# A change to a kernel

A Trainium2 kernel in raw Bass. Each change is traced through the code before it is run; then its result is given, and at the end why.

## The inputs

From the reference program:

~~~python
D_MODEL = 1024
BATCH = 1
SEQ = 512
DEPTH = 1
CHUNK = 64
Q_BLOCK = 128
NORM_EPS = 1e-6
MLA_HEADS = 8
MLA_Q_RANK = 384
MLA_KV_RANK = 256
MLA_NOPE = 64
MLA_ROPE = 32
MLA_QK_DIM = MLA_NOPE + MLA_ROPE
MLA_V = 64
ROPE_THETA = 10000.0
FOX_HEADS = 8
FOX_HEAD_DIM = 64
FOX_WIDTH = FOX_HEADS * FOX_HEAD_DIM
SSM_HEADS = 16
SSM_HEAD_DIM = 64
SSM_INNER = SSM_HEADS * SSM_HEAD_DIM
SSM_GROUPS = 2
SSM_STATE = 128
SSM_CONV = 4
SSM_XBC = SSM_INNER + 2 * SSM_GROUPS * SSM_STATE
D_FF = 2816
FFN_CONV = 3
N_BRANCH = 3
MLA_OUT = MLA_HEADS * MLA_V
MLA_IN = MLA_Q_RANK + MLA_KV_RANK + MLA_ROPE
FOX_IN = 3 * FOX_WIDTH + FOX_HEADS
SSM_IN = SSM_INNER + SSM_XBC + SSM_HEADS
GATE_IN = N_BRANCH * D_MODEL
D_IN = MLA_IN + FOX_IN + SSM_IN + GATE_IN
PLE_DIM = 256
BRANCH_WIDTH = D_MODEL // 2
N_BRANCH_2 = 4
SG_BLOCK = 128
SG_GROUPS = 4
SG_WIDTH = BRANCH_WIDTH
GLA_HEADS = 4
GLA_DK = 64
GLA_DV = BRANCH_WIDTH // GLA_HEADS
GLA_RANK = 16
GLA_TAU = 16.0
ATT_HEADS = 8
ATT_BAND = 9
def setup_inputs(seed=0):
    out = dict(first_inputs(seed))
    for name, value in second_inputs(seed + 1).items():
        if name != "x":
            out[name + "_2"] = value
    return out
def setup_inputs(seed=0):
    import zlib
    import numpy as np
    out = dict(_drawn_inputs(seed))
    spreads = {}
    factors = {'norm_mix_g': 3.041,
     'b_gate': 8.0,
     'mla_q_norm_g': 8.0,
     'mla_kv_norm_g': 8.0,
     'mla_q_gain': 8.0,
     'mla_k_gain': 8.0,
     'fox_q_gain': 8.0,
     'fox_k_gain': 8.0,
     'ssm_conv_b': 22.78,
     'ssm_D': 180.979,
     'ssm_norm_g': 20.242,
     'norm_ffn_g': 3.566,
     'ffn_conv_b': 7.219,
     'sg_ln_g_2': 42.073,
     'sg_ln_b_2': 172.765,
     'gla_b_a_2': 5.881,
     'gla_norm_g_2': 37.459,
     'conv_dw_b_2': 19.132,
     'conv_ln_g_2': 145.233,
     'conv_ln_b_2': 200.0,
     'b_gate_2': 29.6,
     'norm3_g_2': 200.0,
     'b_ple_gate_2': 200.0,
     'norm1_g_2': 2.783,
     'sg_b_2': 29.363,
     'gla_w_a2_2': 3.502,
     'att_rel_bias_2': 24.466,
     'norm2_g_2': 8.0,
     'p_2': 8.0,
     'w_ple_gate_2': 8.0,
     'w_ple_2': 8.0}
    for name, (base, spread) in spreads.items():
        noise = np.random.default_rng([zlib.crc32(name.encode()), seed]).standard_normal(out[name].shape)
        drawn = base * np.exp(spread * noise) if base else spread * noise
        out[name] = __import__('jax').numpy.asarray(drawn.astype(out[name].dtype))
    for name, factor in factors.items():
        out[name] = (out[name] * factor).astype(out[name].dtype)
    return out
~~~

## The kernel

This version passes the check below. Parts that the changes do not touch are left out, as marked.

~~~python
from contextlib import ExitStack
import numpy as np
import concourse.bass as bass
from concourse import mybir
F32 = mybir.dt.float32
F32R = mybir.dt.float32r
I32 = mybir.dt.int32
ALU = mybir.AluOpType
ACT = mybir.ActivationFunctionType
AX = mybir.AxisListType.X
P = 128
EPS = 1e-6
# ... lines 13 to 16 left out
def build(nc, A, out):
    S, DM = A["x"].shape[1:]
    NT = S // P
    KT = DM // P
# ... lines 21 to 23 left out
    HEADS = 8
    HD = 64
    SH = A["ssm_D"].shape[1]
# ... lines 27 to 50 left out
    with ExitStack() as ctx:
        def sb(name, shape, dt=F32):
            return ctx.enter_context(nc.sbuf_tensor(name, shape, dt))
        def sem(name):
            return ctx.enter_context(nc.semaphore(name))
# ... lines 56 to 76 left out
        par = sb("par", [P, 6 * P])
        rows = sb("rows", [P, 6, P])
        ident = sb("ident", [P, P])
        ones = sb("ones", [P, P])
        mask = sb("mask", [P, S])
        tri = sb("tri", [P, P])
        stat = sb("stat", [P, 64])
# ... lines 84 to 94 left out
        hb = sb("hb", [P, 8])
# ... lines 96 to 116 left out
        def gate_tile(tag, i, c):
            if tag == "G2" and i == 0:
                return at(18432, 4, S)[:, c, :]
            G = gate_places(tag)[0]
            return G[:, i % G.shape[1], c, :]
# ... lines 122 to 127 left out
        def at(off, *shape, area=None):
            n = int(np.prod(shape))
            v = (arena if area is None else area)[:, off:off + n]
            if len(shape) == 1:
                return v
            names = "abcd"[:len(shape)]
            return v.rearrange(f"p ({' '.join(names)}) -> p {' '.join(names)}",
                               **{c: s for c, s in zip(names, shape)})
        def bc(ap, shape):
            return ap.to_broadcast(shape)
        pe_done = sem("pe_done")
# ... lines 139 to 149 left out
        consts = sem("consts")
        rows_zero = sem("rows_zero")
        first_params_in = sem("first_params_in")
# ... lines 153 to 163 left out
        par_ready = sem("par_ready")
        ssq_ready = sem("ssq_ready")
        square_sums = sem("square_sums")
        head_sums = sem("head_sums")
# ... lines 168 to 173 stand in the diff
        cos_arg = sem("cos_arg")
        cos_done = sem("cos_done")
        rst_ready = sem("rst_ready")
        dt_ready = sem("dt_ready")
# ... lines 178 to 288 left out
        def pcol(name, k, n=1):
            return par[:, col[name] + k:col[name] + k + n]
# ... lines 291 to 295 left out
        TAPS = A["conv_dw_w_2"].shape[1]
# ... lines 297 to 300 left out
        BIAS = 14336
        GLU, CONV = 23040, 6144
        first_params = [p for p in place if p[1] < P]
        slab_of = {}
        def use(eng, name):
            eng.wait_ge(pe_done, DONE[name])
            return ps[HOME[name][0]]
        def freed(ins, name):
            ins.then_inc(bank_free[HOME[name][0]], 1)
        def taken(eng, name):
# ... lines 311 to 316 stand in the diff
        def _(pe):
            parts = [0]
            def bank(name, counted=True, pinned=None, hold=False):
                if pinned is None:
                    pinned = ring.pop(0)
                    if not hold:
                        ring.append(pinned)
                HOME[name] = (pinned, uses[pinned])
                if counted:
                    DONE[name] = len(DONE) + 1
                slab_of[name] = len(slabs) - 1
                if uses[pinned]:
                    pe.wait_ge(bank_free[pinned], uses[pinned])
                uses[pinned] += 1
                return ps[pinned]
# ... lines 332 to 338 left out
            def slab_read():
                release[-1] = (pe_done, len(DONE))
# ... lines 341 to 344 left out
            def gemm_f(name, w, kt, c0, tiles, src, n0=0, between=None):
                for c in range(tiles):
                    b = bank((name, n0 + c))
# ... lines 348 to 350 left out
                    mm.then_inc(pe_done, 1)
                    if between is not None and c == tiles // 2 - 1:
                        between()
            def gemm_t(name, w, kt, c0, n, src, half=0):
                for t in range(NT):
                    b = bank((name, t, half))
                    for k in range(kt):
                        mm = product(b[:, 0:n], src(k, t), [x[:, k, c0:c0 + n] for x in w], k == 0, k == kt - 1)
                    mm.then_inc(pe_done, 1)
            def gemm_t_long(name, full, c0, src, half=0, k0=0, kn=None, between=None):
                kn = KT if kn is None else kn
                banks = []
                starts = list(range(kn % 4 - 4 if kn % 4 else 0, kn, 4))
                for ks in starts:
                    kt = ks + 4 - max(ks, 0)
                    ks = max(ks, 0)
                    w = slab(kt, 512, full[:, k0 + ks:k0 + ks + kt, c0:c0 + 512])
                    last_slab = ks + kt == kn
                    for t in range(NT):
                        if ks == 0:
                            banks.append(bank((name, t, half), counted=False, hold=between is not None))
# ... lines 372 to 374 left out
                        if last_slab:
                            mm.then_inc(pe_done, 1)
# ... lines 377 to 381 left out
                        if between is not None and ks == 0:
                            between(t)
# ... lines 384 to 398 left out
                normed(k, 0)
                normed(k, 1)
                return HH[:, k, :], HL[:, k, :]
# ... lines 402 to 411 stand in the diff
                        normed(k, half)
                        for c in range(tiles):
                            mm = product(banks[c][:, cols], [x[:, k, c * P:(c + 1) * P] for x in w],
                                         [HH[:, k, cols], HL[:, k, cols]], k == 0, k == KT - 1)
                            if half == 1 and k == KT - 1:
                                mm.then_inc(pe_done, 1)
                                DONE[name, c] = len(DONE) + 1
            def pair(off, tiles):
                return split_at(off, tiles, S), split_at(off + tiles * S, tiles, S)
# ... lines 421 to 425 left out
            def norm_half(half):
                tag, n, _ = norm_now
                pe.wait_ge(xn_ready, NT * n + 2 * half + 2)
                for i in range(KT // 2):
                    b = bank((tag, half, i))
                    for k in (2 * i, 2 * i + 1):
                        for t in range(2):
                            tr = pe.transpose(b[:, (k % 2) * 2 * P + t * P:(k % 2) * 2 * P + (t + 1) * P],
                                              at(XN, NT, DM)[:, 2 * half + t, k * P:(k + 1) * P], ident[:, :])
                    tr.then_inc(pe_done, 1)
            def attention(tags, first, lhs, rhs, v, p, pts, ready, beside_scores=None):
                ring[:] = [b for b in ring if b != PAIR_BANK]
                steps = len(tags) * STEPS
                def turns(step):
                    tag, j, pair, t = step_of(tags, step)
                    for r in (2 * j, 2 * j + 1):
                        if turned(r) == r:
                            b, c = bank((tag, "PT", r)), 0
                        pe.wait_ge(odd_weights_ready if r % 2 else weights_ready, first + step + 1)
                        for kb in range(t + 1):
                            tr = pe.transpose(b[:, (c + kb) * P:(c + kb + 1) * P],
                                              weights(p, r)[:, kb * P:(kb + 1) * P], ident[:, :])
                        c = t + 1
                        if r == 2 * j + 1 or t >= 2:
                            tr.then_inc(pe_done, 1)
                def scores(step):
# ... lines 452 to 455 left out
                    for odd in range(2):
                        b = bank((tag, "S", 2 * j + odd))
                        pe.matmul(b[:, 0:n], lhs(tag, 2 * pair + odd, t), rhs(tag, 2 * pair + odd, n),
                                  start=True, stop=True).then_inc(pe_done, 1)
                def outputs(step):
                    tag, j, pair, t = step_of(tags, step)
                    if t == 0:
                        outs[0] = bank((tag, "O", pair), counted=False, pinned=PAIR_BANK)
# ... lines 464 to 476 left out
                for step in range(steps):
# ... lines 478 to 483 left out
                    if beside_scores is not None:
# ... lines 485 to 497 left out
            def turn_head(tag, which, h, src, d):
                b = bank((tag, which, h))
                for t in range(NT):
                    tr = pe.transpose(b[0:d, t * P:(t + 1) * P], src[:, t, h, 0:d], ident[:, :])
                tr.then_inc(pe_done, 1)
            def turn_heads(tag, which, src, d):
                for h in range(HEADS):
                    turn_head(tag, which, h, src, d)
# ... lines 506 to 518 stand in the diff
                    if i == 0:
                        pe.wait_ge(params_in, 16 * (len(place) - len(first_params)))
                        for j in range(1, NPAR):
                            b = bank(("par", j))
                            pe.transpose(b[:, 0:P], rows[:, j, :], ident[:, :]).then_inc(pe_done, 1)
# ... lines 524 to 529 left out
                b = bank("kr")
                for t in range(NT):
                    tr = pe.transpose(b[:, t * ROPE:(t + 1) * ROPE], at(1024, S)[0:ROPE, t * P:(t + 1) * P],
                                      ident[0:ROPE, 0:ROPE])
                tr.then_inc(pe_done, 1)
                b = bank("cstat")
                taken(pe, ("c", 4))
                pe.wait_ge(square_sums, 2)
                for j, k in enumerate((0, 3)):
                    for t in range(NT):
                        mm = pe.matmul(b[:, 4 * j + t:4 * j + t + 1], sq[:, k, t * P:(t + 1) * P],
                                       ones[:, 0:1], start=True, stop=True)
                mm.then_inc(pe_done, 1)
# ... lines 543 to 558 left out
                b = bank("FT")
                Fc = at(6144, S)
                for t in range(NT):
                    tr = pe.transpose(b[:, t * HEADS:(t + 1) * HEADS], Fc[0:HEADS, t * P:(t + 1) * P],
                                      ident[0:HEADS, 0:HEADS])
                tr.then_inc(pe_done, 1)
# ... lines 565 to 585 left out
            def pe_ssm():
                acc = at(21512, 3, S)
                full = A["w_in"][0].rearrange("(k p) n -> p k n", p=P)
                def turn_conv(c):
# ... lines 590 to 594 left out
                    tr.then_inc(pe_done, 1)
                SS, EB = at(19456, S), at(25088, NT, P)
# ... lines 597 to 602 left out
                tr.then_inc(pe_done, 1)
# ... lines 604 to 607 left out
                mm.then_inc(pe_done, 1)
# ... lines 609 to 621 left out
                def yturn(t):
                    for half in range(2):
# ... lines 624 to 629 left out
                        tr.then_inc(pe_done, 1)
                for t in range(NT):
# ... lines 632 to 636 left out
                    mm.then_inc(pe_done, 1)
                    def arow(q):
# ... lines 639 to 643 left out
                        mm.then_inc(pe_done, 1)
                    if t > 0:
                        taken(pe, ("up", t - 1, 1))
                        for g in range(2):
                            b = bank(("yo", t, g))
                            pe.matmul(b[:, :], BC[:, 2 + g, tok], St[:, g * 512:(g + 1) * 512],
                                      start=True, stop=True).then_inc(pe_done, 1)
                    if t < NT - 1:
                        for g in range(2):
# ... lines 653 to 655 left out
                            pe.matmul(b[:, :], Bt[:, t, g * P:(g + 1) * P], xw[:, g * 512:(g + 1) * 512],
                                      start=True, stop=True).then_inc(pe_done, 1)
# ... lines 658 to 661 left out
                    for q in range(4):
# ... lines 663 to 669 left out
                        if q % 2 == 1:
                            mm.then_inc(pe_done, 1)
# ... lines 672 to 765 left out
            def pe_gla():
# ... lines 767 to 773 left out
                for c in range(2):
                    b = bank(("la", c))
                    pe.matmul(b[:, :], wa2[0:16, c * P:(c + 1) * P], alr[0:16, :],
                              start=True, stop=True).then_inc(pe_done, 1)
# ... lines 778 to 787 left out
                for c in range(2):
# ... lines 789 to 791 left out
                    tr.then_inc(pe_done, 1)
                column_sums("cvar", at(11776, S), 2)
                kz, v = at(16384, NT, 2, 256), at(14336, NT, 512)
                def updates(c0):
                    taken(pe, ("kd", 1))
                    taken(pe, ("gv", NT - 1, 0))
                    for c in range(c0, c0 + 4):
# ... lines 799 to 803 left out
                        mm.then_inc(pe_done, 1)
# ... lines 805 to 824 left out
                def outputs(t):
# ... lines 826 to 833 left out
                    mm.then_inc(pe_done, 1)
# ... lines 835 to 843 left out
                for t in range(NT):
                    pe.wait_ge(gla_out_ready, t + 1)
                    for k in range(4):
                        tr = pe.transpose(banks[k][:, t * P:(t + 1) * P], o[:, t, k * P:(k + 1) * P], ident[:, :])
                        if t == NT - 1:
                            tr.then_inc(pe_done, 1)
            def pe_sgu():
# ... lines 851 to 856 left out
                tr.then_inc(pe_done, 1)
# ... lines 858 to 864 left out
                for g in range(4):
# ... lines 866 to 869 left out
                    mm.then_inc(pe_done, 1)
# ... lines 871 to 879 left out
            def column_sums(name, src, nth):
                b = bank(name)
                pe.wait_ge(conv_added, nth)
                pe.matmul(b[:, :], ones[:, :], src, start=True, stop=True).then_inc(pe_done, 1)
# ... lines 884 to 891 left out
            def pe_ple():
                pt, pin = pair(0, 2), at(7168, NT, 256)
                for half in range(2):
                    gemm_t_long("pg", A["w_ple_gate_2"][0].rearrange("(k p) n -> p k n", p=P), 512 * half, hnt, half,
                                between=(lambda t: norm_half(1) if t == 1 else None) if half == 0 else None)
                    if half == 0:
                        pe.wait_ge(load_in, 16 * 7)
                        for k in range(2):
                            b = bank(("pT", k))
                            for t in range(NT):
                                tr = pe.transpose(b[:, t * P:(t + 1) * P], pin[:, t, k * P:(k + 1) * P], ident[:, :])
                            tr.then_inc(pe_done, 1)
                w = slab(2, DM, A["w_ple_2"][0].rearrange("(k p) n -> p k n", p=P))
                taken(pe, ("pT", 1))
                for t in range(NT):
                    for half in range(2):
                        b = bank(("pp", t, half))
# ... lines 909 to 911 left out
                        mm.then_inc(pe_done, 1)
# ... lines 913 to 929 left out
        def _(sp):
            def parameters():
                sp.wait_ge(rows_zero, 1)
                for ap, start, n in place:
                    if start >= P:
                        sp.dma_start(rows[start % P:start % P + n, start // P, 0:ap.shape[1]], ap)\
                            .then_inc(params_in, 16)
                sp.dma_start(posi[:, :], A["positions"].rearrange("a (t p) -> p (a t)", p=P),
                              allow_slow_non_contiguous=True).then_inc(small_in, 16)
                sp.dma_start(qgr[:, :], A["mla_q_gain"][0, NOPE:DQ].partition_broadcast(P)).then_inc(small_in, 16)
                sp.dma_start(kgr[:, :], A["mla_k_gain"][0, NOPE:DQ].partition_broadcast(P)).then_inc(small_in, 16)
                sp.dma_start(drow[:, :], A["ssm_D"][0].partition_broadcast(P)).then_inc(small_in, 16)
                sp.dma_start(hb[32:32 + HEADS, 0:1], A["fox_b_f"].rearrange("l h -> h l"), allow_slow_non_contiguous=True).then_inc(small_in, 16)
# ... lines 943 to 952 stand in the diff
                    sp.wait_ge(*release[i - RING])
                dst = W[:, i % RING, 0:kt * cols].rearrange("p (k n) -> p k n", k=kt)
                c = 0
                for ap in pieces:
                    n = ap.shape[-1]
                    sp.dma_start(dst[:, :, c:c + n], ap).then_inc(slab_in[i % RING], 16)
                    c += n
            if STOP is None:
                dst = out[0].rearrange("(t p) d -> p t d", p=P)
                for t in range(NT):
                    sp.wait_ge(x_ready, NT + t + 1)
                    sp.dma_start(dst[:, t, :], X[:, t, :]).then_inc(out_done, 16)
                sp.wait_ge(out_done, 16 * NT)
        def boundary(eng, own, k):
            eng.drain().then_inc(own, 1)
            for end in (tensor_end, scalar_end, vector_end, gpsimd_end):
                if end is not own:
                    eng.wait_ge(end, k + 1)
        @block.gpsimd
        def _(pool):
            chain = [0]
            def link(ins):
                chain[0] += 1
                ins.then_inc(pool_chain, 1)
                pool.wait_ge(pool_chain, chain[0])
# ... lines 978 to 980 left out
            def pool_heads():
                causal = at(11328, S)
                use(pool, ("mla", "KT", HEADS - 1))
# ... lines 984 to 987 left out
            def pool_init():
                pool.memset(rows[:, :, :], 0.0).then_inc(rows_zero, 1)
                pool.dma_start(at(0, 320)[0:HEADS, :], A["att_rel_bias_2"][0]).then_inc(rel_in, 16)
                link(pool.memset(ident[:, :], 0.0))
                link(pool.affine_select(out=ident[:, :], in_=ident[:, :], compare_op=ALU.not_equal, fill=1.0,
                                        base=0, pattern=[[-1, P]], channel_multiplier=1))
                link(pool.memset(ones[:, :], 1.0))
# ... lines 995 to 1000 stand in the diff
                last.then_inc(consts, 1)
            def pool_ssm():
                pool.memset(at(19456, S), 0.0).then_inc(pool_zero, 1)
                pool.memset(at(20480, 2, 516)[:, :, 0:3], 0.0).then_inc(pool_zero, 1)
                xt, xw = at(12288, NT, DM), at(21504, DM)
                TS = at(19968, NT, P)
# ... lines 1007 to 1013 left out
                for t in range(NT):
                    x = xt[:, t, :]
                    if t < NT - 1:
                        if t > 0:
                            use(pool, ("up", t - 1, 1))
# ... lines 1019 to 1039 left out
            def pool_convin():
# ... lines 1041 to 1043 left out
                bias = at(BIAS, HEADS, 512)
                for h in range(HEADS):
                    src = bass.AP(rel_dram.tensor, h * 640, [[1, P], [1, 512]])
                    pool.dma_start(bias[:, h, :], src).then_inc(rel_tiles, 16)
# ... lines 1048 to 1054 left out
        def _(act):
            chain = [0]
            roots = [0]
            made = [0]
            def split(upto):
                while made[0] < min(upto + 1, len(slabs)):
                    j = made[0]
                    n = slabs[j][0] * slabs[j][1]
                    act.wait_ge(slab_in[j % RING], 16 * loaded(j))
                    act.activation(WH[:, j % RING, 0:n], W[:, j % RING, 0:n], ACT.Copy).then_inc(slab_hi, 1)
                    made[0] += 1
            def split_piece(j, q):
                assert made[0] == j
                n = slabs[j][0] * slabs[j][1] // 4
                sl = slice(q * n, q * n + n)
                act.wait_ge(slab_in[j % RING], 16 * loaded(j))
                ins = act.activation(WH[:, j % RING, sl], W[:, j % RING, sl], ACT.Copy)
                if q < 3:
                    ins.then_inc(slab_piece, 1)
                else:
                    ins.then_inc(slab_hi, 1)
                    made[0] += 1
            def result(name):
                split(slab_of[name] + 1)
                return use(act, name)
            def link(ins):
                chain[0] += 1
                ins.then_inc(act_chain, 1)
                act.wait_ge(act_chain, chain[0])
            def root(view):
                roots[0] += 1
                act.wait_ge(var_ready, roots[0])
                act.activation(view, view, ACT.Sqrt).then_inc(root_ready, 1)
            def act_init():
# ... lines 1089 to 1098 stand in the diff
                    for k in range(KT):
                        b = use(act, (f"n{n + 1}", half, k // 2))
                        act.activation(HH[:, k, cols], b[:, k % 2 * 256:k % 2 * 256 + 256], ACT.Copy,
                                       scale=pcol(gain, k)).then_inc(hi_ready, 1)
# ... lines 1103 to 1121 stand in the diff
                steps = len(tags) * STEPS
                for now in range(steps + LAG):
                    if now < steps:
                        tag, j, pair, t = step_of(tags, now)
                        for s in (2 * j, 2 * j + 1):
                            taken(act, (tag, "S", s))
                            act.activation(weights(p, s), weights(p, s), ACT.Exp, bias=rowneg[:, s:s + 1],
                                           scale=-1.0, accum_out=rowsum[:, s:s + 1]).then_inc(probs_ready, 1)
                    step = now - LAG
                    tag, j, pair, t = step_of(tags, step)
                    if step >= 0 and t >= 2:
                        if step >= 4:
                            act.wait_ge(pairs_out, first + step - 3)
                        for r in (2 * j, 2 * j + 1):
                            b = use(act, (tag, "PT", r))
                            freed(act.activation(turned_weights(pts, r), b[:, 0:(t + 1) * P], ACT.Copy), (tag, "PT", r))
                    if beside_scores is not None:
                        beside_scores(now)
            def act_turn_head(tag, h, dst, d, gcol):
                b = use(act, (tag, "QT", h))
                freed(act.activation(dst[0:d, h, :], b[0:d, :], ACT.Copy, scale=gq[0:d, gcol:gcol + 1]), (tag, "QT", h))
            def act_turn(tag, dst, d, gcol):
                for h in range(HEADS):
# ... lines 1145 to 1150 stand in the diff
                    act.activation(cg[:, i, :], b[:, :], ACT.Copy,
                                   scale=pcol("q_g", i) if i < 3 else pcol("kv_g", i - 3)).then_inc(hi_ready, 1)
                    if i == 1:
                        split(slab_of["c", 2] + 1)
                        act.wait_ge(cos_arg, 1)
                        act.activation(hb[0:SH, 5:6], hb[0:SH, 2:3], ACT.Exp)
# ... lines 1157 to 1160 left out
                root(stat[:, 0:8])
# ... lines 1162 to 1169 left out
                root(stat2[:, 0:32])
                act.wait_ge(rst_ready, 1)
                for half in range(2):
                    for t in range(NT):
# ... lines 1174 to 1176 left out
                        act.activation(K[:, t, hs, 0:NOPE], bv[:, :, 0:NOPE], ACT.Copy, scale=stat[:, 4 + t:5 + t])
                        freed(act.activation(V[:, t, hs, :], bv[:, :, NOPE:P], ACT.Copy, scale=stat[:, 4 + t:5 + t]), ("ukv", t, half))
# ... lines 1179 to 1186 left out
                link(act.activation(v, at(1024, S)[32:32 + HEADS, :], ACT.Identity, bias=hb[32:32 + HEADS, 3:4],
                                    scale=-1.0))
                softplus(v, a)
                split(slab_of["fq", 0, 0])
                root(stat2[:, 32:64])
# ... lines 1192 to 1213 left out
                act.activation(at(6144, S)[0:SH, :], at(1024, S)[96:96 + SH, :], ACT.Identity, bias=hb[96:96 + SH, 1:2],
                               scale=1.0).then_inc(dt_ready, 1)
# ... lines 1216 to 1226 left out
            def softplus(v, a):
                link(act.activation(a, v, ACT.Abs))
                link(act.activation(a, a, ACT.Exp, scale=-1.0))
                act.activation(a, a, ACT.Ln, bias=1.0).then_inc(soft_ready, 1)
            def act_ssm():
# ... lines 1232 to 1240 left out
                for t in range(NT):
                    tok = slice(t * P, (t + 1) * P)
                    act.activation(w[:, tok], SS[0:SH, tok], ACT.Exp, scale=-1.0,
                                   bias=SS[0:SH, (t + 1) * P - 1:(t + 1) * P])
# ... lines 1245 to 1268 left out
                def sum_squares(t):
                    act.wait_ge(x_ready, t + 1)
                    act.activation(SZ[:, t, :], xt[:, t, :], ACT.Square, accum_out=stat[:, t:t + 1])\
                        .then_inc(ssq_ready, 1)
                    root(stat[:, t:t + 1])
                def scale(t):
                    act.wait_ge(ssm_rs, t + 1)
                    act.activation(xt[:, t, :], xt[:, t, :], ACT.Copy, scale=stat[:, t:t + 1]).then_inc(yn_ready, 1)
# ... lines 1277 to 1306 left out
            def gate_out(tag, n, kind, cc, j):
# ... lines 1308 to 1311 left out
                if kind == "g":
                    if (tag, n, cc, j) == ("G1", 0, 0, 0):
                        act.wait_ge(y_split, 4)
                    for c in (2 * j, 2 * j + 1):
# ... lines 1316 to 1318 left out
                        freed(act.activation(gate_tile(tag, i, c), b[:, :], ACT.Sigmoid,
                                             bias=pcol(bname, n * KT + cc * 4 + c)), ((tag, "g", n, cc), c))
# ... lines 1321 to 1382 left out
            def act_gla():
# ... lines 1384 to 1393 left out
                act.activation(la, la, ACT.Ln, bias=1.0).then_inc(soft_ready, 1)
# ... lines 1395 to 1401 left out
                for c in range(2):
                    for j in range(8):
                        act.activation(ke[:, c, j * 64:(j + 1) * 64], cum[:, c, j * 64:(j + 1) * 64], ACT.Exp,
                                       scale=-1.0, bias=cum[:, c, j * 64 + 63:j * 64 + 64])
# ... lines 1406 to 1421 left out
                act.activation(at(11776, S), at(11776, S), ACT.Sqrt).then_inc(conv_root_ready, 1)
# ... lines 1423 to 1443 left out
            def act_sgu():
# ... lines 1445 to 1451 left out
                for t in range(NT):
                    b = result(("sv", t, 0))
                    freed(act.activation(v[:, t, :], b[:, :], ACT.Gelu_apprx_tanh), ("sv", t, 0))
                split(slab_of["su", 2])
                root(stat[:, 0:4])
# ... lines 1457 to 1459 left out
            def act_convin():
                G = at(8192, 4, S)
# ... lines 1462 to 1470 left out
            def act_conv_out():
                y = at(CONV, 4, S)
                for c in range(4):
                    act.wait_ge(conv_scaled, c + 1)
                    act.activation(y[:, c, :], y[:, c, :], ACT.Silu, scale=pcol("cl_g", c),
                                   bias=pcol("cl_b", c)).then_inc(conf_out, 1)
# ... lines 1477 to 1489 left out
            def act_ple():
                act.dma_start(at(7168, NT, 256), A["p_2"][0, 0].rearrange("(t p) d -> p t d", p=P))\
                    .then_inc(load_in, 16)
                act.dma_start(at(2048, DM), A["b_ple_gate_2"][0].partition_broadcast(P)).then_inc(load_in, 16)
                act.dma_start(at(3072, DM), A["final_g_2"].partition_broadcast(P)).then_inc(load_in, 16)
                pt = split_at(0, 2, S)
                g, gs = at(4096, 2, 512), at(12288, 2, NT, 512)
                for i in range(8):
                    if i == 4:
                        for k in range(2):
                            b = use(act, ("pT", k))
                            act.activation(pt[:, k, :], b[:, :], ACT.Copy).then_inc(hi_ready, 1)
                    split(slab_of["pg", i % 4, i // 4] + 1)
                    taken(act, ("pg", i % 4, i // 4))
# ... lines 1504 to 1510 stand in the diff
                "wout1": lambda: act_norm(1, "ffn_g", "wo1"),
                "ffn1a": lambda: act_ffn1(0, FA),
                "down1a": lambda: act_only_splits("dn1a"), "ffn1b": lambda: act_ffn1(FA, FT),
# ... lines 1514 to 1526 left out
        def _(dve):
            chain = [0]
            roots = [0]
            made = [0]
            highs = [0]
            def split(upto):
                while made[0] < min(upto + 1, len(slabs)):
                    j = made[0]
                    n = slabs[j][0] * slabs[j][1]
                    dve.wait_ge(slab_hi, j + 1)
                    dve.tensor_tensor(WL[:, j % RING, 0:n], W[:, j % RING, 0:n], plain(WH[:, j % RING, 0:n]),
                                      ALU.subtract).then_inc(slab_lo, 1)
                    made[0] += 1
            pieces = [0]
            def split_piece(j, q, high_made=False):
                assert made[0] == j
                n = slabs[j][0] * slabs[j][1] // 4
                sl = slice(q * n, q * n + n)
                if q < 3 and not high_made:
                    pieces[0] += 1
                    dve.wait_ge(slab_piece, pieces[0])
                else:
                    dve.wait_ge(slab_hi, j + 1)
                ins = dve.tensor_tensor(WL[:, j % RING, sl], W[:, j % RING, sl], plain(WH[:, j % RING, sl]),
                                        ALU.subtract)
                if q == 3:
                    ins.then_inc(slab_lo, 1)
                    made[0] += 1
            def result(name):
                split(slab_of[name] + 1)
                return use(dve, name)
# ... lines 1558 to 1563 left out
            def low_of_product(dst, name, scale, hi):
                split(slab_of[name] + 1)
                high()
                freed(dve.scalar_tensor_tensor(dst, ps[HOME[name][0]][:, :], scale, plain(hi), ALU.mult,
                                               ALU.subtract), name)
            def link(ins):
                chain[0] += 1
                ins.then_inc(dve_chain, 1)
                dve.wait_ge(dve_chain, chain[0])
            def rstd(view, n):
                roots[0] += 1
                dve.tensor_scalar(view, view, 1.0 / n, EPS, ALU.mult, ALU.add).then_inc(var_ready, 1)
                dve.wait_ge(root_ready, roots[0])
                link(dve.reciprocal(view, view))
            def dve_init():
                dve.wait_ge(consts, 1)
            def dve_tables():
                for i in range(1, NPAR):
                    b = use(dve, ("par", i))
                    freed(dve.tensor_copy(par[:, i * P:(i + 1) * P], b[:, 0:P]), ("par", i))
                taken(dve, ("par", NPAR - 1))
# ... lines 1585 to 1607 left out
                link(dve.tensor_scalar(hb[32:32 + HEADS, 3:4], hb[32:32 + HEADS, 0:1], -1.0, None, ALU.mult))
# ... lines 1609 to 1613 left out
                link(dve.memset(gq[HD:HD + 2, 2:3], -1.0))
                link(dve.memset(gq[HD:HD + 2, 3:4], 1.0))
                dve.wait_ge(cos_done, 1)
# ... lines 1617 to 1629 stand in the diff
                            high()
                        ins = dve.scalar_tensor_tensor(
                            HL[:, k, cols], ps[HOME[name][0]][:, k % 2 * 256:k % 2 * 256 + 256], pcol(gain, k),
                            plain(HH[:, k, cols]), ALU.mult, ALU.subtract)
                        if k % 2 == 0:
                            ins.then_inc(norm_low, 1)
                        else:
                            freed(ins, name)
                def made(t):
                    scaled(t, n, at(XN, NT, DM)[:, t, :]).then_inc(xn_ready, 1)
                if tag is None:
                    for t in range(NT):
# ... lines 1642 to 1653 stand in the diff
                    dve.wait_ge(x_again, 16)
                for t in range(NT):
# ... lines 1656 to 1664 stand in the diff
                steps = len(tags) * STEPS
                def least(step):
                    tag, j, pair, t = step_of(tags, step)
                    n = (t + 1) * P
                    for s in (2 * j, 2 * j + 1):
                        b = use(dve, (tag, "S", s))
                        if step >= 4:
                            was, i = step_of(tags, step - 4)[:2]
                            use(dve, (was, "PT", turned(2 * i + s % 2)))
                        freed(dve.tensor_tensor_reduce(out=weights(p, s), in0=b[:, 0:n],
                                                       in1=mask(tag, 2 * pair + s % 2)[:, S - n:S],
                                                       scale=1.0, scalar=3.0e38, op0=ALU.add, op1=ALU.min,
                                                       accum_out=rowneg[:, s:s + 1]), (tag, "S", s))
                def divide(step):
                    s = 2 * (step % STEPS)
                    dve.wait_ge(probs_ready, 2 * (first + step + 1))
                    dve.reciprocal(rowinv[:, s:s + 2], rowsum[:, s:s + 2]).then_inc(sums_inverted, 1)
# ... lines 1682 to 1684 left out
                def copy_turned(step):
                    tag, j, pair, t = step_of(tags, step)
                    if t < 2:
                        b = use(dve, (tag, "PT", 2 * j))
# ... lines 1689 to 1697 left out
                for now in range(steps + LAG + 2):
# ... lines 1699 to 1706 left out
                    if beside_scores is not None:
                        beside_scores(now)
            def head_norm(T, sq, d, col0, nth):
                Tv = T.rearrange("p t h d -> p (t h) d")[:, :, 0:d]
                sv = sq.rearrange("p (a d) -> p a d", d=d)
                st = stat2[:, col0:col0 + 32]
                dve.wait_ge(head_squares, nth)
                link(dve.tensor_reduce(st, sv, AX, ALU.add))
# ... lines 1715 to 1738 left out
            def dve_mla():
# ... lines 1740 to 1760 left out
                link(dve.tensor_scalar(stat[:, 0:4], b[:, 0:4], 1.0 / QR, None, ALU.mult))
                freed(dve.tensor_scalar(stat[:, 4:8], b[:, 4:8], 1.0 / KVR, None, ALU.mult), "cstat")
                taken(dve, "cstat")
                rstd(stat[:, 0:8], 1)
                dve.nop().then_inc(rst_ready, 1)
                Qf = at(7168, NT, HEADS * DQ)
                for half in range(2):
                    for t in range(NT):
                        b = result(("uq", t, half))
                        freed(dve.tensor_scalar(Qf[:, t, half * 384:half * 384 + 384], b[:, 0:384],
                                                stat[:, t:t + 1], None, ALU.mult), ("uq", t, half))
# ... lines 1772 to 1790 left out
                dve.tensor_tensor_scan(a, bc(ones[0:HEADS, 0:1], [HEADS, S]), v, 0.0, ALU.mult, ALU.subtract)\
# ... lines 1792 to 1796 left out
                b = use(dve, "FT")
# ... lines 1798 to 1806 left out
                masks = {"mla": mask, "fox": at(11328, S)}
                def beside_scores(step):
                    h, keys = divmod(step - NT, 2)
                    if 0 <= h < HEADS and keys:
# ... lines 1811 to 1818 stand in the diff
                st = stat2[:, col0:col0 + 32]
                dve.wait_ge(head_squares, nth)
                dve.tensor_reduce(st[:, 0:3 * HEADS], beside(2112, 3 * HEADS, HD), AX, ALU.add).then_inc(head_sums, 1)
                dve.tensor_reduce(st[:, 3 * HEADS:], at(6656, HEADS, HD), AX, ALU.add).then_inc(head_sums, 1)
                dve.wait_ge(head_sums, 2 * (nth - 2))
                roots[0] += 1
                dve.tensor_scalar(st, st, 1.0 / HD, EPS, ALU.mult, ALU.add).then_inc(var_ready, 1)
            def fox_scale(T, col0):
# ... lines 1827 to 1829 left out
                link(dve.reciprocal(st, st))
                dve.tensor_tensor(Tv, Tv, bc(st.unsqueeze(2), [P, 32, HD]), ALU.mult).then_inc(heads_ready, 1)
            def dve_turn_head(tag, h, dst, d, gcol):
                b = use(dve, (tag, "KT", h))
# ... lines 1834 to 1838 left out
            def dve_ssm():
                raw, acc = at(20480, 2, 516), at(21512, 3, S)
                xt, Bt = at(12288, NT, DM), at(18432, NT, 256)
                SS, EB = at(19456, S), at(25088, NT, P)
# ... lines 1843 to 1850 left out
                link(dve.tensor_scalar(a, v, hb[0:SH, 4:5], None, ALU.mult))
                for t in range(NT):
                    tok = slice(t * P, (t + 1) * P)
                    ins = dve.tensor_tensor_scan(SS[0:SH, tok], bc(ones[0:SH, 0:1], [SH, P]), a[:, tok], 0.0,
# ... lines 1855 to 1906 left out
                def variance(t):
                    roots[0] += 1
                    dve.wait_ge(ssq_ready, SSQ["ssm"] + t + 1)
                    v = stat[:, t:t + 1]
                    dve.tensor_scalar(v, v, 1.0 / DM, EPS, ALU.mult, ALU.add).then_inc(var_ready, 1)
                def reciprocal(t):
                    dve.wait_ge(root_ready, roots[0])
                    dve.reciprocal(stat[:, t:t + 1], stat[:, t:t + 1]).then_inc(ssm_rs, 1)
# ... lines 1915 to 1921 left out
                for t in range(NT):
# ... lines 1923 to 1940 left out
                    def mix(q):
# ... lines 1942 to 1944 left out
                        if q >= 2:
                            dve.wait_ge(yc_ready, 2 * t + 1) if q == 2 else use(dve, ("yd", t, 0))
# ... lines 1947 to 2090 left out
                                          ALU.subtract).then_inc(h_ready, 1)
            def dve_band():
                bias = at(BIAS, HEADS, 512)
                for i in range(slab_of["aq", 0], slab_of["av", NT - 1, 0] + 1):
# ... lines 2095 to 2102 stand in the diff
                          {"band": at(4096, 4, S)}, beside_scores)
            def dve_gla():
                dve.tensor_scalar(stat2[:, 0:2], pcol("gla_b", 0, 2), -1.0, None, ALU.mult).then_inc(gate_bias_ready, 1)
                lv, la, cum, ke = at(20480, 2, S), at(21504, 2, S), at(2048, 2, S), at(3072, 2, S)
# ... lines 2107 to 2111 left out
                for c in range(2):
                    for j in range(8):
                        sl = slice(64 * j, 64 * j + 64)
                        ins = dve.tensor_tensor_scan(cum[:, c, sl], bc(ones[:, 0:1], [P, 64]), la[:, c, sl], 0.0,
# ... lines 2116 to 2132 left out
                for c in range(2):
                    b = use(dve, ("kd", c))
# ... lines 2135 to 2143 left out
                def updates(c0):
                    for c in range(c0, c0 + 4):
                        b = use(dve, ("upd", c))
# ... lines 2147 to 2214 left out
            def dve_convin():
                G, glu, bias = at(8192, 4, S), at(GLU, 4, 542), at(BIAS, HEADS, 512)
# ... lines 2217 to 2281 left out
            def dve_ple():
                bias, g, gs, tmp = at(2048, DM), at(4096, 2, 512), at(12288, 2, NT, 512), at(5120, 512)
# ... lines 2284 to 2323 left out
def kernel(**inputs):
# ... lines 2325 to 2336 left out
    shape = inputs["x"].shape
# ... lines 2338 to 2341 left out
~~~

## The check

Each version is built for the chip and then run in the instruction-level simulator with its race detector on. The run must end, and the outputs must be finite and agree with the reference within bounds. A version can fail by a data race, a semaphore race, a deadlock, NaN or inf, wrong values, a read of memory that it has not written, or a refusal by the build. The simulator fills memory that was never written with NaN and refuses most reads of bytes that still belong to an earlier tile.

## Change 1, to the kernel above

~~~diff
--- before.py
+++ after.py
@@ -168,6 +168,8 @@
         squares_in = sem("squares_in")
         xn_ready = sem("xn_ready")
         norm_low = sem("norm_low")
+        norm_root = sem("norm_root")
+        gain_in = sem("gain_in")
         mask_ready = sem("mask_ready")
         head_squares = sem("head_squares")
         dve_taps = sem("dve_taps")
@@ -311,6 +313,7 @@
             eng.wait_ge(bank_free[HOME[name][0]], HOME[name][1] + 1)
         def loaded(i):
             return sum(len(slabs[j][2]) for j in range(i % RING, i + 1, RING))
+        NORMS = {0: 0, 1: 1, 2: 2, 3: 3, 4: 4, "final": 5}
         SSQ = {0: 0, "ssm": 4, 1: 8, 2: 12, 3: 16, 4: 20, "final": 24}
         block = ctx.enter_context(nc.Block())
         @block.tensor
@@ -402,10 +405,12 @@
             def hnt(k, t):
                 normed(k, t // 2)
                 return HH[:, k, t * P:(t + 1) * P], HL[:, k, t * P:(t + 1) * P]
-            def gemm_f_by_halves(name, w, tiles):
+            def gemm_f_by_halves(name, w, tiles, between=None):
                 banks = [bank((name, c), counted=False) for c in range(tiles)]
                 for half in range(2):
                     if half == 1:
+                        if between is not None:
+                            between()
                         norm_half(1)
                     cols = slice(half * S // 2, (half + 1) * S // 2)
                     for k in range(KT):
@@ -506,13 +511,16 @@
             after_heads = [None]
             def pe_init():
                 pe.wait_ge(consts, 1)
-                pe.wait_ge(first_params_in, 16 * len(first_params))
-                pe.transpose(bank(("par", 0))[:, 0:P], rows[:, 0, :], ident[:, :]).then_inc(pe_done, 1)
+                pe.wait_ge(gain_in, 16)
+                pe.transpose(bank("gain")[:, 0:KT], rows[0:KT, 0, :], ident[0:KT, 0:KT]).then_inc(pe_done, 1)
             def pe_mla():
+                def first_parameters():
+                    pe.wait_ge(first_params_in, 16 * (len(first_params) - 1))
+                    pe.transpose(bank(("par", 0))[:, 0:P], rows[:, 0, :], ident[:, :]).then_inc(pe_done, 1)
                 for i in range(2):
                     w = slab(KT, 256, win(256 * i, 256 * i + 256))
                     if i == 0:
-                        gemm_f_by_halves("c", w, 2)
+                        gemm_f_by_halves("c", w, 2, first_parameters)
                     else:
                         gemm_f("c", w, KT, 0, 2, hn, 2 * i)
                     slab_read()
@@ -943,10 +951,13 @@
                 sp.dma_start(hb[96:96 + SH, 1:2], A["ssm_dt_bias"].rearrange("l h -> h l"), allow_slow_non_contiguous=True).then_inc(small_in, 16)
                 sp.dma_start(hb[0:SH, 2:3], A["ssm_A_log"].rearrange("l h -> h l"), allow_slow_non_contiguous=True).then_inc(small_in, 16)
             sp.wait_ge(rows_zero, 1)
-            for ap, start, n in first_params:
-                sp.dma_start(rows[start % P:start % P + n, start // P, 0:ap.shape[1]], ap)\
-                    .then_inc(first_params_in, 16)
+            ap, start, n = first_params[0]
+            sp.dma_start(rows[start:start + n, 0, 0:ap.shape[1]], ap).then_inc(gain_in, 16)
             for i, (kt, cols, pieces) in enumerate(slabs):
+                if i == 1:
+                    for ap, start, n in first_params[1:]:
+                        sp.dma_start(rows[start % P:start % P + n, start // P, 0:ap.shape[1]], ap)\
+                            .then_inc(first_params_in, 16)
                 if i == RING:
                     parameters()
                 if i >= RING:
@@ -995,6 +1006,7 @@
                 link(pool.affine_select(out=tri[:, :], in_=ones[:, :], compare_op=ALU.is_ge, fill=0.0,
                                         base=0, pattern=[[1, P]], channel_multiplier=-1))
                 chunk_mask()
+                pool.memset(hb[:, 6:7], EPS)
                 for i in range(ROPE // 2):
                     last = pool.memset(invf[:, i:i + 1], float(np.float32(1.0) / np.float32(
                         np.float32(10000.0) ** (np.float32(2 * i) / np.float32(ROPE)))))
@@ -1089,10 +1101,12 @@
                 xr = A["x"][0].rearrange("(t p) d -> p t d", p=P)
                 for t in range(NT):
                     act.dma_start(X[:, t, :], xr[:, t, :]).then_inc(x_in[t], 16)
-            def square(t):
+            def square(t, nth):
                 act.activation(at(JUNK, NT, DM)[:, t, :], X[:, t, :], ACT.Square, accum_out=stat[:, t:t + 1])\
                     .then_inc(ssq_ready, 1)
-                root(stat[:, t:t + 1])
+                act.wait_ge(ssq_ready, SSQ[nth] + t + 1)
+                act.activation(stat[:, t:t + 1], stat[:, t:t + 1], ACT.Sqrt, bias=hb[:, 6:7], scale=1.0 / DM)\
+                    .then_inc(norm_root, 1)
             def act_norm(n, gain, tag=None):
                 def evict(half):
                     cols = slice(half * S // 2, (half + 1) * S // 2)
@@ -1103,19 +1117,22 @@
                 if tag is None:
                     for t in range(NT):
                         act.wait_ge(x_in[t], 16)
-                        square(t)
+                        act.wait_ge(consts, 1)
+                        square(t, n)
                     for q in range(4):
                         split_piece(0, q)
-                    taken(act, ("par", 0))
+                    taken(act, "gain")
                     evict(0)
+                    split(1)
                     evict(1)
                     return
                 act_only_splits(tag)
+                act.activation(hb[:, 7:8], ones[:, 0:1], ACT.Sqrt)
                 for t in range(NT):
                     if t == NT - 1:
                         evict(0)
                     taken(act, (tag, t, 1))
-                    square(t)
+                    square(t, n)
                 split(slab_of[tag, 0, 1] + 2)
                 evict(1)
             def attention(tags, first, p, pts, beside_scores=None):
@@ -1145,6 +1162,7 @@
                     act_turn_head(tag, h, dst, d, gcol)
             def act_mla():
                 cg, sq = split_at(2048, 5, S), at(15360, 5, S)
+                taken(act, ("par", 0))
                 for i in range(5):
                     b = result(("c", i))
                     act.activation(sq[:, i, :], b[:, :], ACT.Square).then_inc(squares_in, 1)
@@ -1504,7 +1522,7 @@
                     act.activation(gs[:, i // 4, i % 4, :], g[:, i % 2, :], ACT.Sigmoid).then_inc(ple_gates_ready, 1)
                 for t in range(NT):
                     act.wait_ge(ple_added, 2 * t + 2)
-                    square(t)
+                    square(t, "final")
             program = {
                 "init": lambda: (act_init(), act_norm(0, "mix_g")), "mla": act_mla,
                 "ssm": act_ssm, "gates1": act_gates1,
@@ -1617,13 +1635,13 @@
                 dve.tensor_scalar(hb[0:SH, 4:5], hb[0:SH, 5:6], -1.0, None, ALU.mult).then_inc(par_ready, 1)
                 dve.wait_ge(par_ready, 1)
             def scaled(t, nth, dst):
-                dve.wait_ge(ssq_ready, SSQ[nth] + t + 1)
-                rstd(stat[:, t:t + 1], DM)
+                dve.wait_ge(norm_root, NT * NORMS[nth] + t + 1)
+                link(dve.reciprocal(stat[:, t:t + 1], stat[:, t:t + 1]))
                 return dve.tensor_scalar(dst, X[:, t, :], stat[:, t:t + 1], None, ALU.mult)
             def dve_norm(n, gain, tag=None):
-                def lows(half):
+                def lows(half, k0=0, k1=KT):
                     cols = slice(half * S // 2, (half + 1) * S // 2)
-                    for k in range(KT):
+                    for k in range(k0, k1):
                         name = (f"n{n + 1}", half, k // 2)
                         if k % 2 == 0:
                             high()
@@ -1642,12 +1660,15 @@
                         if t == 2:
                             dve_rel_table()
                         made(t)
-                    b = use(dve, ("par", 0))
-                    freed(dve.tensor_copy(par[:, 0:P], b[:, 0:P]), ("par", 0))
-                    taken(dve, ("par", 0))
+                    b = use(dve, "gain")
+                    freed(dve.tensor_copy(par[:, 0:KT], b[:, 0:KT]), "gain")
+                    taken(dve, "gain")
                     for q in range(4):
                         split_piece(0, q)
                     lows(0)
+                    split(1)
+                    b = use(dve, ("par", 0))
+                    freed(dve.tensor_copy(par[:, KT:P], b[:, KT:P]), ("par", 0))
                     lows(1)
                     return
                 if n == 1:
@@ -1656,9 +1677,12 @@
                     add(tag, t, 0)
                 for t in range(NT):
                     add(tag, t, 1)
-                    if t == NT - 1:
-                        lows(0)
-                    made(t)
+                    if 1 <= t < NT - 1:
+                        made(t - 1)
+                lows(0, 0, KT // 2)
+                made(NT - 2)
+                lows(0, KT // 2, KT)
+                made(NT - 1)
                 split(slab_of[tag, 0, 1] + 2)
                 lows(1)
             def attention(tags, first, p, pts, mask, dst, beside_scores=None):
@@ -1811,8 +1835,8 @@
                         dve_turn_head("fox", h, at(19456, HEADS, S), 66, 3)
                     if 20 <= step < 24:
                         split_piece(slab_of["z", 0, 0] - 1, step % 4, True)
-                    if 24 <= step < 28:
-                        split_piece(slab_of["z", 0, 0], step % 4)
+                    if 25 <= step < 29:
+                        split_piece(slab_of["z", 0, 0], (step - 1) % 4)
                 attention(("mla", "fox"), 0, heads_p(), heads_pt(), lambda tag, h: masks[tag],
                           {"mla": at(0, 4, S), "fox": at(2048, 4, S)}, beside_scores)
             def fox_sums(col0, nth):
@@ -2095,8 +2119,8 @@
                     split(i + 1)
                     taps(TAPS_SLAB)
                 def beside_scores(step):
-                    if 8 <= step < 12:
-                        split_piece(slab_of["sv", 0, 0], step % 4)
+                    if 9 <= step < 13:
+                        split_piece(slab_of["sv", 0, 0], (step - 1) % 4)
                     if step == STEPS + 1:
                         taps(12)
                 attention(("band",), 2 * STEPS, band_p(), band_pt(), lambda tag, h: bias[:, h, :],
~~~

### Trace

1. Hunks in order.
 - Semaphores `norm_root` and `gain_in` are added. `NORMS` is added beside `SSQ`.
 - `gemm_f_by_halves` gets `between`, run before `norm_half(1)`.
 - `pe_init` transposes 8 rows into bank `"gain"`. The `("par", 0)` transpose moves into `first_parameters`.
 - SP loads `first_params[0]` first and the rest before slab 1.
 - Pool writes `hb[:, 6:7]` with EPS.
 - ACT `square` does its own Sqrt, with scale 1/DM and bias EPS. `act_norm` waits on `consts` and `"gain"`, does `split(1)` between the evictions, and writes `hb[:, 7:8]`. `act_mla` waits for `("par", 0)`. `act_ple` passes `"final"`.
 - DVE `scaled` keeps only the reciprocal. `lows` takes a range. `par` is copied in two parts. The order of `made` and `lows` changes.
 - Two DVE `split_piece` windows move by one step.

2. `square` and `scaled`. The Square writes `stat[:, t]` by `accum_out` and increments `ssq_ready`. ACT then waits `SSQ[nth] + t + 1`. Increments come in the order norm 0 (1-4), ssm (5-8), norm 1 (9-12), up to final (25-28), which match `SSQ` 0, 4, 8, 12, 16, 20, 24. The same-engine read of the accumulator is therefore covered by a completion wait. Sqrt computes sqrt(sum/1024 + EPS), the old expression. DVE waits `norm_root` at `NT * NORMS[nth] + t + 1`: 1-4 for norm 0, 9-12 for norm 2, 21-24 for final. Only `square` increments it in the printed lines, on one engine. `link` covers the reciprocal before its use as a pointer scalar.

3. Do the `root`/`rstd` counters still pair? ACT drops one `root` per tile and DVE drops one `rstd` per tile. The ssm path keeps `variance` on DVE against `root` on ACT, and `mla` and `sgu` keep their own. Both sides fall by the same number at the same places, so the pairing closes.

4. `hb[:, 6:7]`. Pool issues the memset before the `invf` memsets, whose last one carries `consts`. The Trainium skill's GPSIMD page says an instruction completes when all eight cores signal, and each core takes its share in sequence; a consumer waiting on the last instruction thus has the earlier one too. ACT has `act.wait_ge(consts, 1)` before the first square. The printed DMAs and writes to `hb` use columns 0 to 5, and `hb` is `[P, 8]`. Column 7 is written from `ones` and never read in the printed lines; its writer is always ACT.

5. ACT no longer waits for `var_ready` in a norm, so it runs ahead of DVE. What can it overwrite? `stat[:, t+1]` is a different column from the one DVE is inverting. In norms 1 to 4 `taken(act, (tag, t, 1))` holds Square(t) behind `add(tag, t, 1)`. JUNK[t] is followed by `norm_root`, so even a shared XN place at the same t would be ordered. In norm 0, Square(3) may now run beside `dve_rel_table`. The values of `JUNK` and the table's scratch are left out; Square(0) already ran unordered beside the Pool DMA into `at(0, 320)`. This remains a small open point.

6. The gain path. SP waits `rows_zero`, loads `rows[start:start + n, 0, ...]` and increments `gain_in`. PE reads `rows[0:KT, 0, :]`, an [8, 128] block against an 8×8 identity, giving [128, 8], the same form as `"FT"`. This needs the first placed parameter to be `mix_g` at start 0 with 8 rows of 128. `place` is left out. DVE copies `par[:, 0:KT]`, then `taken(dve, "gain")`; ACT also waits `"gain"` before `evict(0)`. Later loads into `rows[..., 0, ...]` go to other partitions than the eight being read.

7. `DONE` against `pe_done`. Gain takes 1. If `norm_half(0)` follows with four, they are 2-5. The `c` banks are uncounted. `("par", 0)` is 6 and its transpose increments at that point. `norm_half(1)` is 7-10, then `c` 0 and 1 are 11 and 12, assigned at their increments. Numbers follow issue order, and the Trainium skill's TensorE page has matmuls completing in program order.

8. Banks. On a ring of eight: gain 0, half 0 in 1-4, `c` in 5 and 6, par 0 in 7, half 1 in 0-3. Half 1 waits for frees by the gain copy and by `lows(0)`, both before DVE's `split(1)`. PE reaches `first_parameters` only after its half-0 products, which need those same lows, and SP feeds the remaining rows without any wait between slabs 0 and 1. No cycle appears.

9. Start-up on ACT and DVE. ACT: four squares, four pieces of slab 0, gain, `evict(0)`, `split(1)`, `evict(1)`. DVE: four `made`, gain copy, four pieces, `lows(0)`, `split(1)` waiting `slab_hi` 2, the par copy, `lows(1)`. ACT's `split(1)` waits only for slab 1's load, and `made[0]` is 1 on both sides there. The later `result(("c", 0))` asks for `split(1)` and finds it done. `slab_of["c", 0]` is 0, so the count agrees.

10. The second par copy drops its own `taken`. Who reads `par[:, 8:128]` first? ACT waits `taken(act, ("par", 0))` at the start of `act_mla`; `lows(1)` reads only gain columns if step 6 holds. DVE's low part of `c` follows `high()`, whose ACT increment comes after that wait, so the copy is ordered transitively. `dve_tables` also waits for a later DVE increment.

11. Norms 1 to 4 on DVE. After the half-0 adds: add(0,1), add(1,1), made(0), add(2,1), made(1), add(3,1), lows k 0-3, made(2), lows k 4-7, made(3). ACT: squares 0, 1, 2, `evict(0)`, square 3. made(1) needs square 1, which needs add(1,1). `evict(0)` needs PE's transposes, which need `xn_ready` at NT*n + 2, reached after made(1), then `lows` follows. made(2) needs square 2, issued before `evict(0)`. made(3) needs square 3, after `evict(0)`, which needs no later low. Does PE call `norm_half(0)` before producing `(tag, 2, 1)`? Then made(1), now behind add(2,1), would deadlock. That call is in left-out lines; a call after tile 2 or later is safe.

12. `lows(0, 0, 4)` and `lows(0, 4, 8)` cut at an even k, so `high()` and the odd-k `freed` stay paired, with the same `norm_low` counts.

13. Piece windows. Steps 25..28 give q = 24%4 .. 27%4 = 0, 1, 2, 3; steps 9..12 give 0..3. The slab before `slab_of["z", 0, 0]` ends at step 23, so `made[0] == j` holds. DVE's loop runs to `steps + LAG + 2`, with 32 and 16 steps, so all pieces occur. ACT's `split_piece` itself waits only for `slab_in`, not directly for these.

14. No certain fault was found. The riskiest new access is ACT's own read of `stat[:, t]` after the accumulator write, closed by `act.wait_ge(ssq_ready, SSQ[nth] + t + 1)`. The remaining doubts are the placing of `norm_half(0)`, the first entry of `place`, and scratch overlap with JUNK, all unseen. The forecast is a pass.

Verdict before the run: it passes the check (chance of passing: 80 in 100).

### Result

The version passed the check. It also gave the right result on a Trainium2 chip.

## Why change 1 passed

A near version failed with a data race:

~~~text
RaceCondition: Single-core race (core 0)
READ(hb) without proper synchronization with prior op WRITE(hb) which is Pool instruction #30, but this READ is only synchronized with Pool instructions through #4.
Prior Instruction I-11091 :  PL Memset out=[dt.float32@hb_set+6:[[8, 128], [1, 1]]] mode=Const constant=897988541 
Current Instruction I-11324 : ACT Activation wait:S[ssq_ready]>=1 out=[dt.float32@stat_set:[[64, 128], [1, 1]]] in=[dt.float32@stat_set:[[64, 128], [1, 1]], dt.float32@hb_set+6:[[8, 128], [1, 1]], 0.0009765625, 0] func=ActivationFunctionType.Sqrt  update:S[norm_root]++1
~~~

From that version to this one:

~~~diff
--- before.py
+++ after.py
@@ -1007,8 +1007,8 @@
                                         base=0, pattern=[[1, P]], channel_multiplier=-1))
                 chunk_mask()
+                pool.memset(hb[:, 6:7], EPS)
                 for i in range(ROPE // 2):
                     last = pool.memset(invf[:, i:i + 1], float(np.float32(1.0) / np.float32(
                         np.float32(10000.0) ** (np.float32(2 * i) / np.float32(ROPE)))))
-                pool.memset(hb[:, 6:7], EPS)
                 last.then_inc(consts, 1)
             def pool_ssm():
@@ -1118,4 +1118,5 @@
                     for t in range(NT):
                         act.wait_ge(x_in[t], 16)
+                        act.wait_ge(consts, 1)
                         square(t, n)
                     for q in range(4):
~~~

The place most easily broken is the new bias operand. `square` now reads `bias=hb[:, 6:7]` on ACT, and Pool writes that column with `pool.memset(hb[:, 6:7], EPS)`.

Two lines together order the pair. The memset stands before the `invf` loop, so `last.then_inc(consts, 1)` sits on a later Pool instruction. ACT executes `act.wait_ge(consts, 1)` before its first `square`, and later norms follow in ACT's queue.

The near version lacked both. Its memset came after the loop, behind the instruction that carries `consts`, and ACT had no `consts` wait before `square`. The message names exactly this pair: a Pool memset of `hb_set+6` (Pool instruction #30) against the Sqrt with `wait:S[ssq_ready]>=1`, bias `hb_set+6` and scale 0.0009765625, which is the square of tile 0. ACT was ordered only through Pool instruction #4. Its `ssq_ready` wait covers the accumulator, not Pool's write.

By the code, either edit alone would leave the read uncovered: the wait alone would meet an increment attached before the memset, and the move alone would have no waiter. Those halves are not run.

The deciding rule comes from the message and the code: a cross-engine read must be ordered after the write's completion, here by a wait on an increment that a later memset of the writing engine carries. This version also gave the right result on the chip.

The trace in hindsight. Step 4 decided it: it named both the place of the memset ahead of the instruction carrying `consts` and ACT's `act.wait_ge(consts, 1)`. Step 14 ranked the accumulator read of `stat[:, t]` as riskiest; the near version broke at the bias instead, which step 4 had already closed.



Steps 5, 6, 7, 8 and 11 rest on left-out lines: the place of `JUNK`, the first entry of `place`, the first `norm_half(0)`, the ring size and the later `norm_half(0)` call. Step 13 takes `STEPS` and the unseen ACT pieces as given. The pass settles, for the simulated run, the three doubts of step 14: no deadlock from the delayed `made(1)`, the gain rows where expected, and no reported scratch race.

To carry over. When a change turns an immediate into a memory operand written by another engine, find the instruction that carries the increment, check that the write is not issued after it, and check that the reader waits on that increment before its first read.
